# A change to a kernel

A Trainium2 kernel in Tile. Each change is traced through the code before it is run; then its result is given, and at the end why.

## The inputs

From the reference program:

~~~python
D_MODEL = 1024
BATCH = 1
SEQ = 512
DEPTH = 2
CHUNK = 64
HEAD_DIM = 64
N_HEADS_A = 8
N_IDX_HEADS = 8
D_IDX = 64
TOPK_MAX = 256
Q_BLOCK = 128
N_HEADS_B = 8
N_PAST_CHUNKS = 8
BAND = (N_PAST_CHUNKS + 1) * CHUNK
REL_LO = -(CHUNK - 1)
REL_HI = 256
N_REL = REL_HI - REL_LO + 1
ROT_DIM = HEAD_DIM // 4
ROPE_THETA = 500000.0
D_FF = -(-8 * D_MODEL // (3 * 256)) * 256
EPS = 1e-6
W_A = N_HEADS_A * HEAD_DIM
W_B = N_HEADS_B * HEAD_DIM
INDEX_SCALE = (D_IDX ** -0.5) * (N_IDX_HEADS ** -0.5)
IN_SIZES = (W_A, HEAD_DIM, HEAD_DIM, N_IDX_HEADS * D_IDX, D_IDX, N_IDX_HEADS,
            W_B, W_B, W_B, D_MODEL, D_MODEL)
D_IN = sum(IN_SIZES)
kernel_name = 'chunk_causal_hybrid_dsa_band_attention_block'
_drawn_inputs = setup_inputs
def setup_inputs(seed: int = 0) -> dict:
    key = jax.random.key(seed)
    ks = jax.random.split(key, 20)
    f32 = jnp.float32
    D = D_MODEL
    nrm = lambda k, shape, scale: jax.random.normal(k, shape, f32) * scale
    x = nrm(ks[0], (BATCH, SEQ, D), 1.0)
    c = nrm(ks[1], (BATCH, D), 1.0)
    offset = jax.random.randint(ks[2], (BATCH, 1), 0, 4096, dtype=jnp.int32)
    positions = (offset + jnp.arange(SEQ, dtype=jnp.int32)[None, :]).astype(jnp.int32)
    return {
        'x': x,
        'c': c,
        'positions': positions,
        'w_ada': nrm(ks[3], (DEPTH, D, 6 * D), 0.5 * D ** -0.5),
        'b_ada': nrm(ks[4], (DEPTH, 6 * D), 0.02),
        'g_mix': 1.0 + nrm(ks[5], (DEPTH, D), 0.02),
        'w_in': nrm(ks[6], (DEPTH, D, D_IN), D ** -0.5),
        'b_in': nrm(ks[7], (DEPTH, D_IN), 0.02),
        'qn_a': 1.0 + nrm(ks[8], (DEPTH, HEAD_DIM), 0.02),
        'kn_a': 1.0 + nrm(ks[9], (DEPTH, HEAD_DIM), 0.02),
        'qn_b': 1.0 + nrm(ks[10], (DEPTH, HEAD_DIM), 0.02),
        'kn_b': 1.0 + nrm(ks[11], (DEPTH, HEAD_DIM), 0.02),
        'rel_bias': nrm(ks[12], (DEPTH, N_HEADS_B, N_REL), 0.1),
        'w_oa': nrm(ks[13], (DEPTH, W_A, D), W_A ** -0.5),
        'w_ob': nrm(ks[14], (DEPTH, W_B, D), W_B ** -0.5),
        'w_out': nrm(ks[15], (DEPTH, D, D), D ** -0.5),
        'g_ffn': 1.0 + nrm(ks[16], (DEPTH, D), 0.02),
        'w_gu': nrm(ks[17], (DEPTH, D, 2 * D_FF), D ** -0.5),
        'w_down': nrm(ks[18], (DEPTH, D_FF, D), D_FF ** -0.5),
    }
def setup_inputs(seed=0):
    import zlib
    import numpy as np
    out = dict(_drawn_inputs(seed))
    spreads = {}
    factors = {'g_mix': 8.0,
     'b_in': 6.628,
     'qn_a': 8.0,
     'kn_a': 8.0,
     'qn_b': 8.0,
     'kn_b': 8.0,
     'rel_bias': 8.0,
     'g_ffn': 6.64}
    for name, (base, spread) in spreads.items():
        noise = np.random.default_rng([zlib.crc32(name.encode()), seed]).standard_normal(out[name].shape)
        drawn = base * np.exp(spread * noise) if base else spread * noise
        out[name] = jnp.asarray(drawn.astype(out[name].dtype))
    for name, factor in factors.items():
        out[name] = (out[name] * factor).astype(out[name].dtype)
    return out
~~~

## The kernel

This version passes the check below. Parts that the changes do not touch are left out, as marked.

~~~python
import bisect
import heapq
from contextlib import ExitStack
import numpy as np
import concourse.bass as bass
import concourse.tile as tile
from concourse import mybir
from concourse._compat import with_exitstack
F32 = mybir.dt.float32
F32R = mybir.dt.float32r
I32 = mybir.dt.int32
AF = mybir.ActivationFunctionType
OP = mybir.AluOpType
# ... lines 14 to 17 left out
KC = D // 128
TB = L // 128
# ... lines 20 to 36 left out
PE_ADA = (8, 9, 10)
CONC = (0, 1)
PAIRED = (1,)
EARLY_GATE = True
# ... lines 41 to 51 stand in the diff
        pass
def weave(main, side, ratio, lead=0.0):
    done, spent, due = False, 0.0, lead
    for cost in main:
        spent += cost
        while not done and spent >= due:
            step = next(side, None)
            if step is None:
# ... lines 60 to 92 left out
    shape = []
# ... lines 94 to 106 left out
    def bitcast(self, dt):
        return View(self.tile, self.v, self.how + (("bitcast", (dt,), {}),))
# ... lines 109 to 133 left out
class StandIn(View):
    def __init__(self, pool, shape, dt, name, tag, bufs, psum):
        shape = tuple(shape)
        if shape not in GEOM:
            GEOM[shape] = np.empty(shape, np.int8)
        self.base = GEOM[shape]
        self.F = self.base.size // shape[0]
        super().__init__(self, self.base, ())
        self.pool, self.args, self.kw = pool, (list(shape), dt), dict(name=name)
# ... lines 143 to 148 stand in the diff
        if self.made is None:
            self.made = self.pool.tile(*self.args, **self.kw)
        return self.made
class Node:
    __slots__ = ("i", "eng", "calls", "busy", "lat", "pred", "after", "succ", "port", "kind", "nbytes", "rank", "start", "left",
                 "ready", "done", "hold", "gap")
class Program:
    def __init__(self, nc):
        self.nodes, self.slots, self.open, self.last = [], {}, None, None
        self.kept, self.idle, self.far, self.hold, self.gap = {}, False, False, 0.0, 0.0
        self.eng = {"PE": nc.tensor, "DVE": nc.vector, "ACT": nc.scalar, "POOL": nc.gpsimd, "SP": nc.sync}
    def pool(self, pool, psum=False):
        return StandInPool(self, pool, psum)
# ... lines 162 to 170 left out
        n.pred, n.after, n.succ, n.port, n.kind, n.nbytes = set(), set(), [], False, "", 0
        n.hold, n.gap = self.hold, self.gap
# ... lines 173 to 180 left out
    def add(self, eng, method, args, kw):
# ... lines 182 to 187 left out
        n.calls.append((method, args, kw))
        writes = [args[0]] if isinstance(args[0], View) else []
        reads = [a for a in args[1:] if isinstance(a, View)]
        for k, a in kw.items():
            if isinstance(a, View):
                (writes if k == "accum_out" else reads).append(a)
        busy, lat, port = cost(eng, method, writes, reads, args, kw)
        n.lat = n.busy + lat
        n.busy += busy
        n.port |= port
        if method == "dma_start":
            w = (writes + reads)[0]
# ... lines 200 to 206 stand in the diff
        if eng == "PE" and kw.get("tile_position") is not None:
            n.kind = "tiled"
        for a in reads:
            self.touch(n, a, False)
        for a in writes:
            self.touch(n, a, True)
    def touch(self, n, a, write):
        t = a.tile
        box = a.box()
        if not t.users or t.users[-1] != n.i:
            t.users.append(n.i)
# ... lines 218 to 229 left out
    def order(self):
# ... lines 231 to 240 left out
        for tiles in self.slots.values():
            used = [t for t in tiles if t.users]
            for k, t in enumerate(used):
                w = AHEAD.get(t.tag, 1)
# ... lines 245 to 247 left out
        for n in nodes:
            if n.eng == "SP":
                if n.kind == "copy":
# ... lines 251 to 257 stand in the diff
            for t in tiles:
                for x in t.users:
                    ends.setdefault(x, []).append(t)
        spaces = {key: [(0.0, s) for s in range(tiles[0].bufs)] for key, tiles in self.slots.items()}
        for n in nodes:
            n.after -= n.pred
            assert all(p < n.i for p in n.pred | n.after)
            n.left, n.ready = len(n.pred) + len(n.after), n.hold
            for p in n.pred:
                nodes[p].succ.append((n.i, True))
            for p in n.after:
                nodes[p].succ.append((n.i, False))
# ... lines 270 to 277 left out
        sums = [[nodes[x] for x in t.users] for tiles in self.slots.values() for t in tiles if t.tag == "wa"]
        sums = [u for u in sums if len(u) == 2 and u[1].eng == "DVE"]
# ... lines 280 to 286 left out
        kind = ""
# ... lines 288 to 292 left out
        while len(out) < len(nodes):
# ... lines 294 to 300 left out
            for e in self.eng:
# ... lines 302 to 328 left out
                if e == "PE":
# ... lines 330 to 333 left out
                    kind = n.kind
# ... lines 335 to 352 left out
                for s, data in n.succ:
# ... lines 354 to 360 left out
                    m.ready = max(m.ready, r)
                    m.left -= 1
                    if not m.left:
                        heapq.heappush(coming, (m.ready, s))
        return out
    def issue(self):
        def real(a):
            return a.real() if isinstance(a, View) else a
        for i in self.order():
            n = self.nodes[i]
            e = self.eng[n.eng]
            for method, args, kw in n.calls:
                getattr(e, method)(*[real(a) for a in args], **{k: real(a) for k, a in kw.items()})
HOP, MARGIN, COLD, EARLIEST = 0.06, 0.25, 6.5, 20.0
AHEAD = {}
LATE = {"ada": 3.2, "far": 4.0}
EARLY = 5
def cost(eng, method, writes, reads, args, kw):
    n = max(a.free() for a in writes + reads)
    if method == "dma_start":
        return (0.5 if eng == "SP" else 1.2), 2.2, False
    if eng == "PE":
# ... lines 383 to 385 left out
        if kw.get("tile_position") is not None:
# ... lines 387 to 390 left out
    on_psum = any(a.tile.psum for a in reads)
    half = 0.11 if on_psum and writes and writes[0].v.shape[0] == 64 else 0.0
# ... lines 393 to 408 left out
    elif method in ("tensor_scalar", "tensor_copy", "memset"):
# ... lines 410 to 435 left out
class StandInPool:
    def __init__(self, program, pool, psum):
        self.program, self.pool, self.psum = program, pool, psum
    def tile(self, shape, dt, name=None, tag=None, bufs=1):
        t = StandIn(self.pool, shape, dt, name, tag, bufs, self.psum)
        if tag is not None:
            same = self.program.slots.setdefault((id(self.pool), tag), [])
            t.key = (id(self.pool), tag)
            same.append(t)
        return t
@with_exitstack
def trunk(ctx, tc, xT_d, cT_d, pos_d, wada_d, wadaT_d, cols_d, wmisc_d, wy_d, bmisc_d, by_d, wg_d, qk16_d, relb_d, wo_d, wout_d,
          wgu_d, wdn_d, out_d):
    nc = tc.nc
    prog = Program(nc)
    V, S, G, T, Q = (prog.engine(e) for e in ("DVE", "ACT", "POOL", "PE", "SP"))
    const = ctx.enter_context(tc.tile_pool(name="const", bufs=1))
    wts = ctx.enter_context(tc.tile_pool(name="wts", bufs=3))
    work = ctx.enter_context(tc.tile_pool(name="work", bufs=2))
    small = ctx.enter_context(tc.tile_pool(name="small", bufs=4))
# ... lines 456 to 461 stand in the diff
    PAIRS = ("kA", "kB")
    UB = {"qA": 8, "kA": 1, "kB": 4, "qB": 4, "vb": 4, "sx": TUNE["sx"], "pt": 8, "wk": 3, "yo": 8}
    PB = {"pj": 4, "s": 2, "t": 1, "y": 1}
    def unit(tag, dt=F32):
        return work.tile([128, 512], dt, name="u_" + tag, tag=tag, bufs=UB[tag])
    def unit2(tag, dt=F32):
        return work.tile([128, 2, 512], dt, name="u_" + tag, tag=tag, bufs=UB[tag])
    def two(tag, dt=F32):
# ... lines 470 to 472 left out
        return unit(tag, dt), unit(tag, dt)
    def unit4(dt=F32):
        return work.tile([128, TB, 512], dt, name="u_z", tag="z", bufs=1)
    def ps(tag):
        return psum.tile([128, 512], F32, name="p_" + tag, tag=tag, bufs=PB[tag])
# ... lines 478 to 482 left out
    def sm(tag, w, bufs=4):
        return small.tile([128, w], F32, name="s_" + tag, tag=tag, bufs=bufs)
    HALF = (slice(0, 256), slice(256, 512))
# ... lines 486 to 498 left out
    G.affine_select(idn, idn, pattern=[[1, 128]], compare_op=OP.is_equal, fill=0.0, base=0, channel_multiplier=-1)
# ... lines 500 to 509 left out
        prog.gap = 1.4 if a == 2 else 0.0
# ... lines 511 to 516 left out
        prog.idle = True
        for _ in range(n):
            T.matmul(p[:, 0:128], idn, a[:, 0:128], start=True, stop=True)
        prog.idle = False
# ... lines 521 to 547 left out
        G.tensor_tensor(cs, cs, cs, op=OP.mult)
# ... lines 549 to 565 left out
        V.tensor_scalar(i, r.bitcast(I32), 1, None, op0=OP.logical_shift_right)
        V.tensor_scalar(y.bitcast(I32), i, -1.0, RSQRT_SEED, op0=OP.mult, op1=OP.add)
        for _ in range(3):
# ... lines 569 to 573 left out
    def ada(l, blocks, ws=None):
        for i, b in enumerate(blocks):
            if ws is None:
                w = wts.tile([128, 1024], F32, name="w_ada", tag="wa", bufs=2)
            else:
                w = ws[i]
            Q.dma_start(w, wada_d[l, b])
            V.tensor_tensor_reduce(w, w, cb, 1.0, col(l, "bada")[:, b:b + 1], op0=OP.mult, op1=OP.add,
                                   accum_out=mod[l][:, b:b + 1])
# ... lines 583 to 588 stand in the diff
    apart = [False, 0]
    pace = [0.0, 0.0]
    def queue_ada(l, blocks):
        pending.extend((l, b) for b in blocks)
    def flush_ada(l, last):
        while any(x == (l, last) for x in pending):
            a, b = pending.pop(0)
            ada(a, [b])
    def tick():
        pace[1] = pace[1] + pace[0] if pending else 0.0
        while pending and pace[1] >= 1.0:
            pace[1] -= 1.0
            a, b = pending.pop(0)
            ada(a, [b])
    def operand():
        t = wts.tile([128, 2, 1024], F32R, name="w_hl", tag="w2", bufs=WB["w2"])
# ... lines 605 to 613 stand in the diff
            G.dma_start(hi[:, :n], src)
            S.activation(lo[:, :n], hi[:, :n].bitcast(F32), AF.Copy, scale=-1.0)
            G.dma_start(lo[:, :n], src, accum_op=OP.add)
            return hi, lo
        raw = wts.tile([128, 1024], F32, name="w_raw", tag="wr", bufs=WB["wr"])
        Q.dma_start(raw[:, :n], src)
        hi, lo = operand()
        S.activation(hi[:, :n], raw[:, :n], AF.Copy)
        if pool is None:
            pool = mode[0]
        e = G if pool and nw[0] % pool == pool - 1 else V
        nw[0] += 1
        e.tensor_tensor(lo[:, :n], raw[:, :n], hi[:, :n].bitcast(F32), op=OP.subtract)
        return hi, lo
# ... lines 628 to 633 left out
    def norm_tiles():
        return [(work.tile([128, 512], F32R, name="h_hi", tag="hh", bufs=KC),
                 work.tile([128, 512], F32R, name="h_lo", tag="hl", bufs=KC)) for k in range(KC)]
    def norm_gain(l, nm, scn):
        g = sm("g", KC, 2)
        V.scalar_tensor_tensor(g, modcol(l, scn, 0, KC), 1.0, col(l, nm), op0=OP.add, op1=OP.mult)
        return g
    def norm_scale(rb, c):
# ... lines 642 to 652 left out
        S.activation(rb[:, c], pr[:, 0:c.stop - c.start], AF.Copy)
        yield 1.0
    def norm_apply(l, g, shn, rb, hs, ks, c, ts=None, tag="sx"):
        for k in ks:
            hi, lo = hs[k][0][:, c], hs[k][1][:, c]
            t = unit(tag)[:, 0:c.stop - c.start] if ts is None else ts[k][:, c]
            V.scalar_tensor_tensor(t, xT[:, k, c], g[:, k:k + 1], rb[:, c], op0=OP.mult, op1=OP.mult)
            S.activation(hi, t, AF.Identity, bias=modcol(l, shn, k))
            V.scalar_tensor_tensor(lo, t, modcol(l, shn, k), hi.bitcast(F32), op0=OP.add, op1=OP.subtract)
    def tblk(h, t):
        return tuple(a[:, t * 128:(t + 1) * 128] for a in h)
    def y_group(hs, l, g, pp, k0=0, k1=4, ts=range(TB), ws=None):
# ... lines 665 to 671 stand in the diff
                hi, lo = ws[kp]
            for j in range(2):
                k = 2 * kp + j
                w = (hi[:, j * 512:(j + 1) * 512], lo[:, j * 512:(j + 1) * 512])
                for t in ts:
                    mm3(pp[t], tblk(hs[k], t), w, k == 0, k == KC - 1)
                    yield 0.65
    def misc_group(hs, l, pm, k0=0, k1=2, ts=range(TB), ws=None):
        for kp in range(k0, k1):
            if kp not in ws:
                ws[kp] = weights(wmisc_d[l, :, kp * 800:(kp + 1) * 800], 800)
            w = ws[kp][0].both
            for j in range(4):
                k = 4 * kp + j
                c = slice(j * 200, (j + 1) * 200)
                for t in ts:
                    xh, xl = tblk(hs[k], t)
                    parts = [(pm[t][:, 0:400], xh, w[:, :, c]), (pm[t][:, 0:200], xl, w[:, 0, c])]
# ... lines 690 to 693 left out
    def x_block(w, hs, p, cost=0.65):
        n = len(hs)
        for k in range(n):
            mm3(p, w[k] if isinstance(w, list) else tuple(a[:, k * 128:(k + 1) * 128] for a in w), hs[k], k == 0, k == n - 1)
            yield cost
    def weights_in(src, n, homes):
        raw = wts.tile([128, 1024], F32, name="w_raw", tag="wr", bufs=WB["wr"])
        Q.dma_start(raw[:, :n], src)
        parts = []
        for o, tag in zip(range(0, n, 512), homes):
            c = slice(0, min(512, n - o))
            hi, lo = (work.tile([128, 512], F32R, name=t, tag=t, bufs=2) for t in tag) if "relw" in tag else two(tag[0], F32R)
# ... lines 706 to 709 left out
    def bias(src, off, n):
        b = work.tile([128, 512], F32, name="bias", tag="bias", bufs=1)[:, 0:n]
        Q.dma_start(b, bass.AP(tensor=src.tensor, offset=src.offset + off, ap=[[0, 128], [1, n]]))
        return b
    def rope(z, n, cg, sg, e):
        sh = [128, TB, n, 16]
        a, b = (unit("sx")[:, 0:TB * n * 16].rearrange("p (t h d) -> p t h d", t=TB, h=n) for _ in range(2))
# ... lines 717 to 719 left out
                            sg[:, :, None, 8 * j:8 * j + 8].to_broadcast([128, TB, n, 8]), op=OP.mult)
        e.tensor_tensor(a, z16, cg[:, :, None, :].to_broadcast(sh), op=OP.mult)
        e.tensor_tensor(z16, a, b, op=OP.add)
# ... lines 723 to 728 stand in the diff
            sq = unit("sx")
            S.activation(sq, z[:, t, :], AF.Square)
            V.tensor_reduce(r[:, t * H:(t + 1) * H], sq.rearrange("p (h d) -> p h d", h=H), axis=AX.X, op=OP.add)
        r = rsqrt_sum(r, TB * H)
        return r.rearrange("p (t h) -> p t h", t=TB)
    def q_stacks(z, heads, tag, out, cost, off=0):
        for i in range(0, len(heads), 2):
            p = bank("s")
            with prog.atom():
                for t in range(TB):
                    T.transpose(p[:, t * 128:(t + 1) * 128], z[:, t, off + i * 64:off + (i + 2) * 64], idn)
            halves = (slice(0, 64), slice(64, 128))
# ... lines 741 to 747 left out
    def k_dup(zs, tag, out, key, cost, colm=None):
# ... lines 749 to 752 left out
        both = unit2(tag, F32R)
        hi, lo = both[:, 0, :], both[:, 1, :]
# ... lines 755 to 772 left out
    def attend(l, pairs, qs, ks, vs, add, scale, tag, out, lag, more=None, items=None, vcol=None):
# ... lines 774 to 777 left out
        def pt_place(pr, qb, j):
            key, at = {0: (("a", j), 384), 1: ("b", 256 * j), 2: (("a", j), 0), 3: (("c", j), 0)}[qb]
# ... lines 780 to 782 left out
        for i in range(len(items) + lag + TUNE["av"][l] + 1):
            if i < len(items):
# ... lines 785 to 791 left out
                bias = add(h, qb)
                if qb == 0:
                    V.tensor_tensor(s[:, :n], p[:, n:2 * n], bias, op=OP.add)
                    bias = s[:, :n]
# ... lines 796 to 808 left out
            if late and i >= late[0][0] + TUNE["av"][l]:
                pr = late.pop(0)[1]
                both = ((pr - 1, ps("y")), (pr, ps("pj"))) if more else ((pr, ps("y")),)
# ... lines 812 to 829 left out
            if lag <= i < len(items) + lag:
# ... lines 831 to 833 left out
                pt = bank("t")
# ... lines 835 to 842 left out
    def scaled_tiles():
        return [unit("pt") for _ in range(KC - 1)] + [work.tile([128, 512], F32, name="relw", tag="relw", bufs=TUNE["relw"])]
    hs = norm_tiles()
    rb = unit("pt")
    hy = scaled_tiles() if 0 in PAIRED else None
    g0 = sm("g0", KC, 1)
# ... lines 849 to 851 left out
    def ada_load(k):
        tag = "yo" if k % 2 else "kB"
        for j, b in enumerate((8 + k, k)):
            if k == 0 or j == 0:
                blk[b] = two(tag)
                src = wadaT_d[PE_ADA.index(b)] if b in PE_ADA else wada_d[0, b]
# ... lines 858 to 863 left out
    both = const.tile([128, 1], F32, name="both")
# ... lines 865 to 867 left out
        ws = blk.pop(b)
# ... lines 869 to 876 left out
        elif b in PE_ADA:
# ... lines 878 to 905 left out
    def raw_load(src, n):
        raw = wts.tile([128, 1024], F32, name="w_raw", tag="wr", bufs=WB["wr"])
        Q.dma_start(raw[:, :n], src)
        return raw
    def split(raw, n, tag=None, part=1024):
# ... lines 911 to 914 left out
        elif tag is None:
            both = operand()
# ... lines 917 to 956 left out
    prog.hold = TUNE["hold_p"]
    V.tensor_copy(posr, pos)
    prog.hold = 0.0
# ... lines 960 to 964 left out
    V.tensor_scalar(turns, ang, INV_2PI, MAGIC, op0=OP.mult, op1=OP.add)
# ... lines 966 to 970 left out
    S.activation(cs, ang, AF.Sin, scale=0.5)
# ... lines 972 to 976 left out
    pp = [ps(t) for t in ("s", "s", "t", "y")]
    for k in range(KC):
        hi, lo = hs[k]
# ... lines 980 to 1007 left out
        for t in range(TB):
            xh, xl = tblk(hs[k], t)
            if t in CONC:
                parts = [(pm[t], xh, w[:, :, c]), (pm[t][:, 0:200], xl, w[:, 0, c])]
            else:
                parts = [(pm[t], xh, w[:, 0, c]), (pm[t], xh, w[:, 1, c]), (pm[t], xl, w[:, 0, c])]
            first = k == 0 and (t in CONC or t % 2 == 0)
# ... lines 1015 to 1026 left out
    for l in range(DEPTH):
        qk16 = qk16t[:, l]
        bgh = sm("bgh", 16, 1)
        prog.hold = 0.0 if l else TUNE["hold_c"]
# ... lines 1031 to 1044 left out
        prog.hold = 0.0
# ... lines 1046 to 1055 left out
        Q.dma_start(bm, bass.AP(tensor=bmisc_d.tensor, offset=bmisc_d.offset + l * 200, ap=[[0, 128], [1, 200]]))
# ... lines 1057 to 1112 left out
        def normalised(half, z):
            r = head_scale(z)
            kds = []
            for t in range(TB):
                kd = unit("yo")
# ... lines 1118 to 1121 left out
                for h in range(4, 8):
                    S.activation(z3[:, h, :], z3[:, h, :], AF.Copy, scale=r[:, t, h:h + 1])
                kds.append(kd)
            kq[half] = z, kds
        def kq_group(half):
            pp = [ps("pj") for _ in range(TB)]
# ... lines 1128 to 1136 stand in the diff
        if l in PAIRED:
            V.tensor_tensor(vcol, col(l, "bv"), col(l, "bkq"), op=OP.add)
        fa, fb = [], []
        def pair_operands():
            dsh = sm("dsh", 4, 1)
            V.tensor_tensor(dsh, modcol(l, "sh_m", 4, 4), modcol(l, "sh_m", 0, 4), op=OP.subtract)
            for k in range(4):
# ... lines 1144 to 1152 left out
                S.activation(hi[:, HALF[1]], y[:, HALF[1]], AF.Copy)
                V.tensor_tensor(lo[:, HALF[1]], y[:, HALF[1]], hi[:, HALF[1]].bitcast(F32), op=OP.subtract)
                fb.append((hi, lo))
                hi, lo = unit("yo", F32R), unit("yo", F32R)
                S.activation(hi, x, AF.Copy)
                S.activation(lo, hi.bitcast(F32), AF.Copy, scale=-1.0)
                G.dma_start(lo, x, accum_op=OP.add)
                fa.append((hi, lo))
            for k in range(4):
                y, (hi, lo) = hy[k + 4], fb[k]
                S.activation(hi[:, HALF[0]], y[:, HALF[0]], AF.Copy)
                S.activation(lo[:, HALF[0]], hi[:, HALF[0]].bitcast(F32), AF.Copy, scale=-1.0)
# ... lines 1165 to 1212 stand in the diff
                        mm3(pp[t], lhs(j, t), ws[j], start and j == 0, j == 3, skip_group_check=True)
                        yield 0.65
# ... lines 1215 to 1251 stand in the diff
        def rel(h):
            if h in (2, 3):
                w = unit("qA")
            elif h < 6:
                w = work.tile([128, 512], F32, name="relw", tag="relw", bufs=TUNE["relw"])
# ... lines 1257 to 1260 left out
            prog.far = True
            Q.dma_start(w, relb_d[l, h])
            prog.far = False
# ... lines 1264 to 1274 left out
        def branch_b(half):
            heads = list(range(4 * half, 4 * half + 4))
# ... lines 1277 to 1281 left out
            yield from attend(l, [heads[0:2], heads[2:4]], qbs, kbs, lambda h, c: vb[c][:, 64 * h:64 * h + 64], add,
                              lambda h, qb: -1.0, "yo", yb, TUNE["lag_b"][l],
                              vcol=[vcol[:, 2 * half + i:2 * half + i + 1] for i in range(2)] if l in PAIRED else None)
        qa = {}
        def qa_group():
            pp = [ps("pj") for _ in range(TB)]
# ... lines 1288 to 1296 stand in the diff
            rope(z.rearrange("p t (h d) -> p t h d", h=H), H, tabs[0][0], tabs[0][1], V)
            qa["z"], qa["r"] = z, rn
        ka, qs = {}, {}
        def stacks_a():
            dup(0)
            yield from k_dup(dups(0), "kA", ka, 0, TUNE["st_a"][l], colA)
            while "z" not in qa:
                yield 0.3
            yield from q_stacks(qa["z"], list(range(H)), "kB", qs, TUNE["st_a"][l])
        def branch_a():
            yield from attend(l, [(2 * i, 2 * i + 1) for i in range(4)], qs, {h: ka[0] for h in range(H)},
# ... lines 1308 to 1310 left out
                              lambda: work.tile([128, 512], F32, name="relw", tag="relw", bufs=TUNE["relw"]),
                              [(pr, qb, j) for p in (0, 2) for qb in range(TB) for pr in (p, p + 1) for j in range(2)])
        mB, ta = [], [acc] if l == 0 and EARLY_GATE else []
        def out_b():
            spare[0] = True
            for n in range(8):
                if n % 2 == 0:
                    wo = weights(wo_d[l, 1, n // 2], 1024)
                p = ps("pj")
                yield from x_block(tuple(a[:, (n % 2) * 512:(n % 2 + 1) * 512] for a in wo), yb, p)
                m = unit("qB" if n < 4 else "vb")
                S.activation(m, p, AF.Copy)
                mB.append(m)
        def gate(which, ns):
            spare[0] = True
            for n in ns:
# ... lines 1327 to 1333 stand in the diff
                    V.scalar_tensor_tensor(mB[n], tg, 1.0, mB[n], op0=OP.add, op1=OP.mult)
                else:
                    ta.append(tg)
        def vb_group():
            pp = [ps("pj") for _ in range(TB)]
            yield from y_group(hs, l, 3, pp)
            b = bias(by_d, l * 2560 + 1536, 512)
            vb.extend(unit("vb") for _ in range(TB))
            y_evac(pp, b, vb)
        def first():
            if l not in PAIRED:
                yield from kq_group(0)
                yield from vb_group()
                return
            z = unit4()
            vb.extend(unit("vb") for _ in range(TB))
            yield from pair_group(1, 3, z, vb)
            normalised(0, z)
        if l in PAIRED:
            pair_operands()
        g2, g3 = TUNE["g2"][l], TUNE["g3"][l]
# ... lines 1355 to 1365 left out
        apart[0] = False
# ... lines 1367 to 1372 left out
        for n in range(8):
            if n % 2 == 0:
                wo = weights(wo_d[l, 0, n // 2], 1024)
            p2 = ps("pj")
            run(x_block(tuple(a[:, (n % 2) * 512:(n % 2 + 1) * 512] for a in wo), ya, p2))
# ... lines 1378 to 1380 left out
            hi, lo = (mu[2 * n], mu[2 * n + 1]) if mu[2 * n] is not None else two("kB" if n < 4 else "qB", F32R)
            S.activation(hi, m, AF.Copy, scale=0.5)
            V.scalar_tensor_tensor(lo, m, 0.5, hi.bitcast(F32), op0=OP.mult, op1=OP.subtract)
            mg.append((hi, lo))
        def residual(p, n, c, gt):
            V.scalar_tensor_tensor(xT[:, n, c], p, modcol(l, gt, n), xT[:, n, c], op0=OP.mult, op1=OP.add)
        def split(hi, lo, x):
# ... lines 1388 to 1394 stand in the diff
            residual(p, n, FULL, "gt_m")
            sumsq(n)
        ws = {5: weights(wout_d[l, 5], 1024, 0)}
        for n, homes in ((6, (("pt", "pt"), ("pt", "pt"))), (7, (("kA", "kA"), ("relw", "relw")))):
# ... lines 1399 to 1401 left out
        hs = norm_tiles()
        rb = unit("pt")
        def out_half(c):
            for n in (5, 6, 7):
                p = ps("pj")[:, 0:256]
                yield from x_block(ws[n], [(a[:, c], b[:, c]) for a, b in mg], p, 0.33)
                residual(p, n, c, "gt_m")
                sumsq(n, c)
        def norm_half(g, shn, c, ks=range(KC)):
            yield from norm_scale(rb, c)
            norm_apply(l, g, shn, rb, hs, ks, c, hx)
        hx = [unit("qA") for _ in range(KC)]
        run(out_half(HALF[0]))
# ... lines 1415 to 1420 stand in the diff
        aa = []
        def a_tiles(f):
            if len(aa) == f:
                tags = names[2 * f:2 * f + 2]
                aa.append(two(tags[0], F32R) if tags[0] == tags[1] else tuple(unit(t, F32R) for t in tags))
            return aa[f]
        def gate_up(fs, c):
            n = c.stop - c.start
            hc = [(a[:, c], b[:, c]) for a, b in hs]
            for f in fs:
                if f not in wgu:
                    wgu[f] = weights(wgu_d[l, f], 1024)
                p = ps("pj")[:, 0:n]
# ... lines 1434 to 1445 left out
        b11, b21, b22 = ([(a[:, c], b[:, c]) for a, b in hs[k:k + 4]] for k, c in ((0, HALF[0]), (4, HALF[0]), (4, HALF[1])))
        t1, t2, t3, t4 = [], [], [], []
        def fast_operands():
# ... lines 1449 to 1451 left out
            for k in range(4):
# ... lines 1453 to 1459 left out
                for x, (u, v) in ((a, (t1, t3)), (b, (t4, t2))):
                    hi, lo = (unit(tags.pop(0), F32R) for _ in range(2))
                    S.activation(hi, x, AF.Copy)
                    if len(t1) + len(t2) >= 6:
                        V.tensor_tensor(lo, x, hi.bitcast(F32), op=OP.subtract)
                    else:
                        S.activation(lo, hi.bitcast(F32), AF.Copy, scale=-1.0)
                        G.dma_start(lo, x, accum_op=OP.add)
                    u.append((hi[:, HALF[0]], lo[:, HALF[0]]))
                    v.append((hi[:, HALF[1]], lo[:, HALF[1]]))
# ... lines 1470 to 1475 stand in the diff
            Q.dma_start(wu, wgu_d[l, FC + f])
            A, B = slice(0, 512), slice(512, 1024)
            w0 = operand()
            split(w0[0][:, A], w0[1][:, A], wg[:, A])
            s3 = work.tile([128, 512], F32, name="bias", tag="bias", bufs=1)
# ... lines 1481 to 1484 left out
            w1 = operand()
# ... lines 1486 to 1490 left out
            w3 = tuple(work.tile([128, 512], F32R, name="relw", tag="relw", bufs=2) for _ in range(2)) if f % 2 else two("kA", F32R)
            split(*w3, wg[:, B])
            def product(p, w, o, x, start):
                for j in range(4):
                    mm3(p, tuple(a[:, o + j * 128:o + (j + 1) * 128] for a in w), x[j], start and j == 0, j == 3,
                        skip_group_check=True)
# ... lines 1497 to 1526 left out
        def down(n, c, ws, f0, f1, home=None):
            p = ps("pj")[:, 0:c.stop - c.start]
            m = 8 if f0 == 0 else 7
            for i, c0 in enumerate(range(f0, f1, m)):
                if i * m == len(ws):
                    src = wdn_d[l, n, :, c0 * 128:(c0 + m) * 128]
# ... lines 1533 to 1549 left out
        def down_operands():
            homes = ["hh", "hl"] * 8 + ["pt"] * 8 + ["kA"] * 2 + ["yo"] * 2
            def home():
# ... lines 1553 to 1569 left out
        def down_fast(n):
            w = KH * 128
            ga, gb = (wts.tile([128, 1024], F32, name="w_raw", tag="wr", bufs=WB["wr"])[:, 0:w] for _ in range(2))
# ... lines 1573 to 1576 left out
            def parts(x):
                hi, lo = (t[:, 0:w] for t in operand())
                split(hi, lo, x)
                return [(hi[:, j:j + 128], lo[:, j:j + 128]) for j in range(0, w, 128)]
# ... lines 1581 to 1588 left out
            def product(p, ws, x, start=True):
                for j in range(KH):
                    mm3(p, ws[j], x[j], start and j == 0, j == KH - 1, skip_group_check=True)
            lower = [[(h[:, HALF[i]], o[:, HALF[i]]) for h, o in aa[f:f + KH]] for f, i in
                     ((FS, 0), (FS + KH, 0), (FS + KH, 1))]
            b11, b21, b22 = lower
# ... lines 1595 to 1620 left out
            product(re, parts(gb), b22)
            residual(re, n, HALF[1], "gt_f")
            if l == DEPTH - 1:
                Q.dma_start(out_d[:, n + 1, :], xT[:, n + 1, :])
                for h in HALF:
                    Q.dma_start(out_d[:, n, h], xT[:, n, h])
            else:
                sumsq(n)
                sumsq(n + 1)
        pace[0] = len(pending) / 53.6
        for f in range(3, FS):
# ... lines 1632 to 1641 stand in the diff
        for n in pairs:
            down_fast(n)
        for n in range(pairs[-1] + 2, 7 if l + 1 == DEPTH else 6):
            run(down(n, FULL, [], FS, FC))
        if l + 1 < DEPTH:
            flush_ada(l + 1, 15)
            g = norm_gain(l + 1, "gmix", "sc_m")
            hs_next, rb = norm_tiles(), unit("pt")
            hy = scaled_tiles() if l + 1 in PAIRED else None
        ws, w6 = [], []
# ... lines 1652 to 1659 left out
        hs, l0 = hs_next, l
# ... lines 1661 to 1664 left out
        pp = [ps("pj") for _ in range(TB)]
# ... lines 1666 to 1715 left out
def kernel(**inputs):
# ... lines 1717 to 1720 left out
    args = [nc.dram_tensor(f"in_{k}", arrays[k].shape, mybir.dt.from_np(arrays[k].dtype), kind="ExternalInput").ap()
# ... lines 1722 to 1728 left out
~~~

## The check

Each version is built for the chip and then run in the instruction-level simulator with its race detector on. The run must end, and the outputs must be finite and agree with the reference within bounds. A version can fail by a data race, a semaphore race, a deadlock, NaN or inf, wrong values, a read of memory that it has not written, or a refusal by the build. The simulator fills memory that was never written with NaN and refuses most reads of bytes that still belong to an earlier tile. Tile gives a tile its slot at its first write; tiles of one tag take their slots in the order in which the code first writes them, while other ready work may be reordered; a deadlock over slots is found when the kernel is built.

## Change 1, to the kernel above

~~~diff
--- before.py
+++ after.py
@@ -41,11 +41,11 @@
 ADA_ORDER = ("sh_m", "sc_m", "gt_m", "sh_f", "sc_f", "gt_f")
 TUNE = {
     "r1": [2.457, 2.666], "l1": [6.778, 5.112], "r2": [0.571, 1.214], "l2": [1.07, 1.1], "r3": [2.13, 1.539],
-    "l3": [3.46, 5.943], "r4": [1.3, 1.3], "l4": [20.0, 12.2], "lag_a": [3, 4], "lag_b": [3, 2], "av": [2, 2], "g2": [3, 0],
+    "l3": [3.46, 5.943], "r4": [1.3, 1.3], "l4": [20.0, 12.2], "lag_a": [3, 4], "lag_b": [3, 2], "av": [2, 2], "g2": [3, 1],
     "st_i": [0.836, 1.128], "st_b": [0.92, 0.673], "st_a": [0.839, 1.198], "topk": [0.842, 0.691], "s": [0.107, 0.174],
     "warm": [2, 3, 5, 4], "warm_c": 3, "warm2": 0, "hold_c": 20.0, "hold_p": 15.6, "ada3": 1.109, "ada4": 1.22,
     "ada5": 1.305, "ada_ffn": 53.622, "wr": 3, "w2": 3, "relw": 2, "sx": 4, "spare_s": 2, "spare_t": 2, "pool_mix": 0,
-    "pool_ffn": 0, "n1": 2.185, "n2": 2.4, "n3": 2.505, "n4": 2.196, "nb": 0.715, "ada_rank": 0.5, "kq": 3, "g3": [3, 6],
+    "pool_ffn": 0, "n1": 2.185, "n2": 2.4, "n3": 2.505, "n4": 2.196, "nb": 0.715, "ada_rank": 0.5, "kq": 3, "gp": 2, "hold_a": 0.0, "late1": 0, "late4": 0, "ch": 5, "g3": [3, 6],
 }
 def run(gen):
     for _ in gen:
@@ -143,6 +143,7 @@
         if tag is not None:
             pass
         self.tag, self.bufs, self.psum, self.made = tag, bufs, psum, None
+        self.dram = name is not None and name.startswith("dram")
         self.seen = []
         self.users = []
     def get(self):
@@ -200,7 +201,9 @@
             n.nbytes = 4 * w.v.size
             if w.tile.tag == "wa":
                 n.kind = "ada"
-            elif reads:
+            elif any(a.tile.dram for a in writes):
+                n.kind = "spill"
+            elif any(not a.tile.dram for a in reads):
                 n.kind = "copy"
             elif self.far:
                 n.kind = "far"
@@ -251,7 +254,7 @@
                     continue
                 if len(loads) >= EARLY:
                     n.after.add(loads[-EARLY])
-                if n.kind != "ada":
+                if n.kind not in ("ada", "spill"):
                     loads.append(n.i)
         ends = {}
         for tiles in self.slots.values():
@@ -456,6 +459,7 @@
     psum = ctx.enter_context(tc.tile_pool(name="psum", bufs=1, space=bass.MemoryType.PSUM))
     const, wts, work, small = (prog.pool(p) for p in (const, wts, work, small))
     psum = prog.pool(psum, True)
+    dram = prog.pool(ctx.enter_context(tc.tile_pool(name="dram", bufs=1, space=bass.MemoryType.DRAM)))
     ctx.enter_context(tc.manual_schedule(engines={mybir.EngineType.PE, mybir.EngineType.DVE, mybir.EngineType.Activation,
                                                   mybir.EngineType.Pool, mybir.EngineType.SP}))
     WB = {"wr": TUNE["wr"], "w2": TUNE["w2"]}
@@ -583,6 +587,44 @@
     def modcol(l, nm, k, n=1):
         b = ADA_ORDER.index(nm) * 8 + k
         return mod[l][:, b:b + n]
+    sums, chores = {}, []
+    def queue_sums(l, g0, g1):
+        store = dram.tile([128, 2, 4, 1024], F32, name=f"dram{l}{g0}", tag=f"dram{l}{g0}", bufs=1)
+        def make(i, k, first, second):
+            d = sums[l, g0, i, k] = store[:, k, i, :]
+            Q.dma_start(d, first())
+            G.dma_start(d, second(), accum_op=OP.add)
+        for k in range(2):
+            b11, b12, b21, b22 = (wy_d[l, g, j + k] for g, j in ((g0, 0), (g1, 0), (g0, 2), (g1, 2)))
+            for i, u, v in ((0, lambda b=b11: b, lambda b=b12: b), (2, lambda b=b12: b, lambda b=b22: b),
+                            (1, lambda b=b22: b, lambda k=k: sums[l, g0, 0, k]),
+                            (3, lambda b=b21: b, lambda k=k: sums[l, g0, 1, k])):
+                chores.append(lambda a=(i, k, u, v): make(*a))
+    ready = {}
+    def queue_parts(key, src):
+        def make(i):
+            if not i:
+                ready[key] = [dram.tile([128, 2, 512], F32R, name=f"dram{key}{j}", tag=f"dram{key}{j}", bufs=1) for j in range(2)]
+            c = slice(512 * i, 512 * i + 512)
+            w = wts.tile([128, 2, 512], F32R, name="parts", tag="parts", bufs=1)
+            G.dma_start(w[:, 0, :], src()[:, c])
+            S.activation(w[:, 1, :], w[:, 0, :].bitcast(F32), AF.Copy, scale=-1.0)
+            G.dma_start(w[:, 1, :], src()[:, c], accum_op=OP.add)
+            Q.dma_start(ready[key][i], w)
+        for i in range(2):
+            chores.append(lambda i=i: make(i))
+    def parts_of(key):
+        tick()
+        t = operand()
+        for i in range(2):
+            Q.dma_start(t[0].both[:, :, 512 * i:512 * i + 512], ready[key][i])
+        return t
+    def any_weights(key, src, *a):
+        return parts_of(key) if key in ready else weights(src, 1024, *a)
+    def chore(n):
+        for c in chores[:n]:
+            c()
+        del chores[:n]
     nw = [0]
     mode = [TUNE["pool_mix"]]
     pending = []
@@ -605,9 +647,9 @@
         hi, lo = t[:, 0, :], t[:, 1, :]
         hi.both = t
         return hi, lo
-    def weights(src, n, pool=None):
+    def weights(src, n, pool=None, plain=False):
         tick()
-        if apart[0]:
+        if apart[0] and not plain:
             apart[1] += 1
             own = apart[1] % 4 < 3
             hi, lo = operand() if own else (wts.tile([128, 1024], F32R, name=n, tag="wr", bufs=3) for n in ("w_hi", "w_lo"))
@@ -665,7 +707,7 @@
         spare[0] = False
         for kp in range(k0, k1):
             if ws is None or kp not in ws:
-                hi, lo = weights(wy_d[l, g, kp], 1024)
+                hi, lo = any_weights(f"y{l}{g}{kp}", wy_d[l, g, kp])
                 if ws is not None:
                     ws[kp] = hi, lo
             else:
@@ -723,6 +765,11 @@
     def y_evac(pp, b, dst):
         for t in range(TB):
             V.tensor_tensor(dst[t], pp[t], b, op=OP.add)
+    def y_late(pp, l, g, z):
+        for t in range(TB):
+            S.activation(z[:, t, :], pp[t], AF.Copy)
+            G.dma_start(z[:, t, :], bass.AP(tensor=by_d.tensor, offset=by_d.offset + l * 2560 + 512 * g,
+                                            ap=[[0, 128], [1, 512]]), accum_op=OP.add)
     def head_scale(z):
         r = sm("hr", TB * H, 1)
         for t in range(TB):
@@ -1128,9 +1175,12 @@
             yield from y_group(hs, l, 1 + half, pp, 0, TUNE["kq"] if half and l in PAIRED else 0)
             apart[0] = half == 1
             yield from y_group(hs, l, 1 + half, pp, TUNE["kq"] if half and l in PAIRED else 0)
-            b = bias(by_d, l * 2560 + 512 * (1 + half), 512)
             z = unit4()
-            y_evac(pp, b, [z[:, t, :] for t in range(TB)])
+            if half and l in PAIRED and TUNE["late1"]:
+                y_late(pp, l, 1 + half, z)
+            else:
+                b = bias(by_d, l * 2560 + 512 * (1 + half), 512)
+                y_evac(pp, b, [z[:, t, :] for t in range(TB)])
             normalised(half, z)
         kq, vb, yb, ya = {}, [], [], []
         vcol = sm("vcol", 4, 1)
@@ -1165,48 +1215,16 @@
                 G.dma_start(lo[:, HALF[0]], y[:, HALF[0]], accum_op=OP.add)
         def pair_group(g0, g1, z, v):
             spare[0] = False
-            def raw(g, k, home):
-                if home == "qB":
-                    x = [unit(home), unit(home)]
-                elif home == "relw":
-                    x = [work.tile([128, 512], F32, name="relw", tag="relw", bufs=TUNE["relw"]) for _ in range(2)]
-                else:
-                    x = wts.tile([128, 1024], F32, name="w_raw", tag=home, bufs=WB.get(home, 2))
-                    x = [x[:, 0:512], x[:, 512:1024]]
-                    if home == "wr":
-                        Q.dma_start(x[0].tile, wy_d[l, g, k])
-                        return x
-                for i in range(2):
-                    Q.dma_start(x[i], wy_d[l, g, k, :, i * 512:(i + 1) * 512])
-                return x
-            def parts(xs):
-                ws = []
-                for x in xs:
-                    hi, lo = operand()
-                    for o, u in zip((0, 512), x):
-                        S.activation(hi[:, o:o + 512], u, AF.Copy)
-                        V.tensor_tensor(lo[:, o:o + 512], u, hi[:, o:o + 512].bitcast(F32), op=OP.subtract)
-                        ws.append((hi[:, o:o + 512], lo[:, o:o + 512]))
-                return ws
-            def added(xs, g, k0):
-                for k, x in enumerate(xs):
-                    for i, u in enumerate(x):
-                        G.dma_start(u, wy_d[l, g, k0 + k, :, i * 512:(i + 1) * 512], accum_op=OP.add)
-            def apart_parts(g, k0):
+            def parts(src):
                 ws = []
                 for k in range(2):
-                    for i in range(2):
-                        hi, lo = unit("pt", F32R), unit("pt", F32R)
-                        src = wy_d[l, g, k0 + k, :, i * 512:(i + 1) * 512]
-                        G.dma_start(hi, src)
-                        S.activation(lo, hi.bitcast(F32), AF.Copy, scale=-1.0)
-                        G.dma_start(lo, src, accum_op=OP.add)
-                        ws.append((hi, lo))
+                    hi, lo = weights(src(k), 1024)
+                    ws += [(hi[:, o:o + 512], lo[:, o:o + 512]) for o in (0, 512)]
                 return ws
-            def combine(xs, ys, op):
-                for x, y in zip(xs, ys):
-                    for u, v in zip(x, y):
-                        V.tensor_tensor(u, u, v, op=op)
+            def block(g, k0):
+                return parts(lambda k: wy_d[l, g, k0 + k])
+            def added(i):
+                return parts(lambda k: sums[l, g0, i, k])
             def product(pp, lhs, ws, start=True):
                 for j in range(4):
                     for t in range(2):
@@ -1215,37 +1233,28 @@
             def of(xs, k0, t0):
                 return lambda j, t: tblk(xs[k0 + j], t0 + t)
             r1, r2 = [ps("pj") for _ in range(2)], [ps("pj") for _ in range(2)]
-            b11 = [raw(g0, 0, "wr"), raw(g0, 1, "wr")]
-            b12 = [raw(g1, 0, "qB"), raw(g1, 1, "qB")]
-            added(b12, g0, 0)
-            b22 = [raw(g1, 2, "wr"), raw(g1, 3, "relw")]
             b = bias(by_d, l * 2560 + 512 * g0, 512)
-            yield from product(r1, of(hs, 0, 0), parts(b11))
+            yield from product(r1, of(hs, 0, 0), block(g0, 0))
             for t in range(2):
                 V.tensor_tensor(v[t], r1[t], b, op=OP.add)
-            r4 = [ps("t"), ps("y")]
-            yield from product(r4, of(fb, 0, 2), parts(b12))
-            combine(b12, b22, OP.add)
-            yield from product(r2, of(fa, 0, 0), parts(b12))
+            yield from product(r2, of(fa, 0, 0), added(1))
             for t in range(2):
                 V.tensor_tensor(v[t], v[t], r2[t], op=OP.subtract)
-            for x, y in zip(b11, b12):
-                for u, w in zip(x, y):
-                    V.tensor_tensor(u, w, u, op=OP.subtract)
             r3 = [ps("pj") for _ in range(2)]
-            yield from product(r3, of(fa, 0, 2), parts(b11))
+            yield from product(r3, of(fa, 0, 2), added(2))
             for t in range(2):
                 V.tensor_tensor(v[2 + t], v[t], r3[t], op=OP.add)
-            w21 = apart_parts(g0, 2)
-            added(b12, g0, 2)
-            yield from product(r1, of(hs, 4, 0), w21, False)
+            yield from product(r1, of(hs, 4, 0), block(g0, 2), False)
             for t in range(2):
                 V.tensor_tensor(z[:, t, :], r1[t], b, op=OP.add)
+            r4 = [ps("t"), ps("y")]
+            yield from product(r4, of(fb, 0, 2), added(0))
+            for t in range(2):
                 V.tensor_tensor(v[2 + t], r4[t], v[2 + t], op=OP.subtract)
-            yield from product(r3, of(hs, 4, 2), parts(b12), False)
+            yield from product(r3, of(hs, 4, 2), added(3), False)
             for t in range(2):
                 V.tensor_tensor(z[:, 2 + t, :], r3[t], v[t], op=OP.add)
-            yield from product(r4, of(fb, 0, 0), parts(b22), False)
+            yield from product(r4, of(fb, 0, 0), block(g1, 2), False)
             for t in range(2):
                 V.tensor_tensor(v[t], r4[t], v[t], op=OP.subtract)
         last = []
@@ -1288,9 +1297,12 @@
             yield from y_group(hs, l, 4, pp)
             while l in PAIRED and len(qbs) < H:
                 yield 0.3
-            b = bias(by_d, l * 2560 + 2048, 512)
             z = unit4()
-            y_evac(pp, b, [z[:, t, :] for t in range(TB)])
+            if l in PAIRED and TUNE["late4"]:
+                y_late(pp, l, 4, z)
+            else:
+                b = bias(by_d, l * 2560 + 2048, 512)
+                y_evac(pp, b, [z[:, t, :] for t in range(TB)])
             r = head_scale(z)
             rn = small.tile([128, TB, H], F32, name="rqn", tag="rqn", bufs=1)
             V.tensor_scalar(rn, r, -1.0, None, op0=OP.mult)
@@ -1327,7 +1339,8 @@
                 if l == which == n == 0 and EARLY_GATE:
                     continue
                 p = ps("pj")
-                yield from x_block(weights(wg_d[l, 8 * which + n], 1024), hs, p)
+                plain = l in PAIRED and which == 0 and n < TUNE["gp"]
+                yield from x_block(any_weights(f"g{l}{8 * which + n}", wg_d[l, 8 * which + n], None, plain), hs, p)
                 tg = unit("sx" if which else "qA")
                 S.activation(tg, p, AF.Tanh, bias=bgh[:, 8 * which + n:8 * which + n + 1], scale=0.5)
                 if which:
@@ -1388,7 +1401,9 @@
             S.activation(hi, x, AF.Copy)
             V.tensor_tensor(lo, x, hi.bitcast(F32), op=OP.subtract)
         apart[0] = False
+        prog.hold = TUNE["hold_a"] if l in PAIRED else 0.0
         flush_ada(l, 23)
+        prog.hold = 0.0
         for n in range(0, 5):
             p = ps("pj")
             run(x_block(weights(wout_d[l, n], 1024), mg, p))
@@ -1415,6 +1430,12 @@
         weave(out_half(HALF[1]), norm_half(g, "sh_f", HALF[0]), 1.0, TUNE["n1"])
         pace[0] = 0.0
         if l + 1 < DEPTH:
+            if l + 1 in PAIRED:
+                queue_sums(l + 1, 1, 3)
+                for k in range(TUNE["kq"], 4):
+                    queue_parts(f"y{l + 1}2{k}", lambda k=k, m=l + 1: wy_d[m, 2, k])
+                for n in range(8):
+                    queue_parts(f"g{l + 1}{n}", lambda n=n, m=l + 1: wg_d[m, n])
             queue_ada(l + 1, [b for k in range(8) for b in (8 + k, k)] + list(range(16, 48)))
         names = [t for t, n in (("kB", 8), ("qB", 4), ("vb", 4), ("qA", 8), ("kB", 8), ("qB", 4),
                                 ("vb", 4), ("wk", 3), ("yo", 1)) for _ in range(n)]
@@ -1470,6 +1491,8 @@
         zt = unit4()
         def gate_up_fast(f):
             tick()
+            if f >= 3 + TUNE["ch"]:
+                chore(2)
             wg = wts.tile([128, 1024], F32, name="w_raw", tag="wr", bufs=WB["wr"])
             wu = zt[:, 2 * (f % 2):2 * (f % 2) + 2, :].rearrange("p a b -> p (a b)")
             Q.dma_start(wg, wgu_d[l, f])
@@ -1632,10 +1655,12 @@
             gate_up_fast(f)
         flush_ada(l, 47)
         for n in range(8):
+            chore(1)
             run(down(n, FULL, [], 0, FS))
         for f in range(FS, FC):
             gate_up_fast(f)
         pairs = ((4,),(4,6))[l]
+        chore(len(chores))
         down_operands()
         for n in range(pairs[0]):
             run(down(n, FULL, [], FS, FC))
~~~

### Trace

1. Hunks in diff order.
 - `TUNE`: `g2[1]` 0→1; new keys `gp`, `hold_a`, `late1`, `late4`, `ch`.
 - `StandIn.dram`: flag taken from the name.
 - `add` and `order`: new SP kind "spill", left out of `loads`.
 - A DRAM pool named `dram`.
 - `queue_sums`, `queue_parts`, `parts_of`, `any_weights`, `chore`: DRAM tiles `[128,2,4,1024]` F32 and `[128,2,512]` F32R, SBUF tag "parts" (1 buffer), operand tag "w2".
 - `weights`: `plain` argument.
 - `y_group` and `gate`: use `any_weights`.
 - `y_late`, `kq_group`, `qa_group`: alternative bias path.
 - `pair_group`: operands come from the stored sums; `r4` (banks "t", "y") moves later.
 - `hold` around `flush_ada(l, 23)`.
 - Chore queueing, and three draining places in the FFN.

2. Switches. `late1` and `late4` are 0, so `y_late` never runs. The bias load only moves after `unit4()`; it is still written by `Q.dma_start(b, ...)` before `y_evac` reads it. `hold_a` is 0.0, so that hold changes nothing.

3. Are the stored sums the right ones? For k=0 the chores are: i=0, b11 then +b12; i=2, b12 then +b22; i=1, b22 then + sum 0; i=3, b21 then + sum 1. The old code formed b12+b11 for `r4`, then that +b22 for `r2`, then that minus b11 (b12+b22) for `r3`, then the three-term sum + b21 for the second part of `r3`. The new calls `added(0)`, `added(1)`, `added(2)`, `added(3)` match in that order. The lambdas bind `b=` and `k=` as defaults, so k=1 does not leak into k=0. `sums[l, g0, 0, k]` is looked up when called, after chore i=0 has stored it. Values agree.

4. Does the PSUM order in `pair_group` hold? `r1` starts with `block(g0, 0)`, is read into `v`, continues with `False` on `block(g0, 2)`, and is read into `z`. `r4` is now created just before `product(r4, of(fb, 0, 2), added(0))`, whose start flag is true. It is read with `r4[t] - v[2+t]`, after `v[2+t]` was set from `r3`, and then continues with b22 for `v[t] = r4 - v[t]`. The `z[:, 2+t, :]` line reads `v[t]` before that last update, as it did. `r3` can take the "pj" banks that `r2` gives up after its subtraction. Holding "t" and "y" for a shorter time adds no slot cycle here.

5. Are all chores done before layer 1? The count is 2·4 sums plus (1 + 8)·2 parts, with `kq` = 3 giving only `y123`: 26. `gate_up_fast` runs two per call from f=8, the `down` loop one per trip, and `chore(len(chores))` drains the rest before `down_operands()`. At l=1 the queue is empty and nothing is queued again. Every key has both halves: `make(0)` creates the two DRAM tiles and writes the first, `make(1)` writes the second. So `ready` is filled before `parts_of` reads it.

6. Accumulating DMAs. `Q.dma_start(d, first())` is followed by `G.dma_start(d, second(), accum_op=OP.add)` on the same bytes. The Trainium skill's DMA page says the queue gives no order here and a completion wait is needed. `d` is a view of a tile, recorded by `self.touch(n, a, True)` in the program and as a pool tile by Tile, so the wait is generated. The accumulation is on the GpSimd queue, as that page requires. The i=1 read of sum 0 is also a tile access. No race shows.

7. Slots. The single "parts" buffer is written by G, S, G and read by the spill; the next chore's first write can wait on that spill, which depends on nothing later. `parts` in `pair_group` takes two operands of three, with raws in "wr". No cycle appears. "parts" adds 2·512·4 = 4096 bytes per partition; the full SBUF total cannot be formed from the printed lines.

8. Are the new DMAs legal for their engines? The candidates are those with an F32R destination.
 - `G.dma_start(w[:, 0, :], src()[:, c])`: F32 to F32R, on GpSimd.
 - `G.dma_start(w[:, 1, :], ..., accum_op=OP.add)`: GpSimd.
 - `Q.dma_start(ready[key][i], w)`: source `wts.tile([128, 2, 512], F32R, ...)`, destination `dram.tile([128, 2, 512], F32R, ...)`, issued from SP.
 - `Q.dma_start(t[0].both[:, :, 512 * i:512 * i + 512], ready[key][i])`: F32R DRAM tile into `operand()`, whose tile is `[128, 2, 1024], F32R`, issued from SP.
 
 The question is whether F32R to F32R counts as a plain copy. The Trainium skill's "DMA: Bandwidth & Descriptors" says that a cast during DMA is tied to GpSimd at build time, and that a float32r source is read as float32, so a float32r destination always casts. Equal declared types therefore do not help: both SP transfers are casts.

9. Does something turn these views into F32 first? Neither line has `.bitcast(F32)`, though the activation between them does: `w[:, 0, :].bitcast(F32)`. `issue` passes `a.real()` and the arguments straight to the engine method. `Q` is `prog.engine("SP")`, which maps to `nc.sync`. The printed SP weight loads go into F32 tiles such as `w_raw`; printed loads into F32R, as in `weights` under `apart`, go through `G`. Lines 182 to 187 of `add` are left out, and nothing printed retargets the engine.

10. Is the path reached? `queue_parts` is called at l=0, because 1 is in `PAIRED`, for `y123` and `g10` to `g17`. Step 5 shows all its chores run, so `Q.dma_start(ready[key][i], w)` is issued 18 times, independent of schedule. The layer-1 gate then adds the loads in `parts_of`.

11. Remaining places. The "copy" test becomes `any(not a.tile.dram for a in reads)`; a load from a DRAM tile is thus not a copy and joins `loads`, while output stores still read SBUF and stay "copy". `plain` only bypasses the `apart` path, and gates 0 to 7 of layer 1 come from `ready` anyway. These close.

12. Weighing. The arithmetic, ordering and slots hold on the printed lines. The first obstacle is the SP queue carrying DMAs into float32r destinations, a cast which that queue may not do; it is met while building, before any simulation. What remains uncertain is whether the builder treats F32R to F32R strictly as stated. The forecast is a refusal by the build.

Verdict before the run: the build refuses it (chance of passing: 27 in 100).

### Result

The version was refused by the build.

~~~text
ValueError: only gpsimd can initiate dmas that cast (dtypes that differ, or float32r to float32r), but attempted to cast in_=AP(tensor=Tile(name='parts_92', shape=VecI64([128, 2, 512]), dtype=dt.float32r, base_partition=0, manual_sbuf_range=None, manual_base_name=None, donated_from=None), offset=0, ap=[[1024, 128], [512, 2], [1, 512]], const_val=None, runtime_checks=(), dep_tracking_offset=None) to out=AP(tensor=Tile(name='dramy1230_5300', shape=VecI64([128, 2, 512]), dtype=dt.float32r, base_partition=0, manual_sbuf_range=None, manual_base_name=None, donated_from=None), offset=0, ap=[[1024, 128], [512, 2], [1, 512]], const_val=None, runtime_checks=(), dep_tracking_offset=None)
  line 1750, in kernel: trunk(tc, *args, out)
  line 1701, in trunk: prog.issue()
  line 376, in issue: getattr(e, method)(*[real(a) for a in args], **{k: real(a) for k, a in kw.items()})
~~~

## Trying a fix

Step 8 found this: `parts_92` to `dramy1230_5300`, both float32r with pattern [[1024, 128], [512, 2], [1, 512]], is the SP spill in `queue_parts`, raised at line 376 in `issue`. The SP reload in `parts_of` has the same slip, so both transfers need the GpSimd queue.

~~~diff
--- before.py
+++ after.py
@@ -611,5 +611,5 @@
             S.activation(w[:, 1, :], w[:, 0, :].bitcast(F32), AF.Copy, scale=-1.0)
             G.dma_start(w[:, 1, :], src()[:, c], accum_op=OP.add)
-            Q.dma_start(ready[key][i], w)
+            G.dma_start(ready[key][i], w)
         for i in range(2):
             chores.append(lambda i=i: make(i))
@@ -618,5 +618,5 @@
         t = operand()
         for i in range(2):
-            Q.dma_start(t[0].both[:, :, 512 * i:512 * i + 512], ready[key][i])
+            G.dma_start(t[0].both[:, :, 512 * i:512 * i + 512], ready[key][i])
         return t
     def any_weights(key, src, *a):
~~~

GpSimd may cast, and converting values already in float32r again should leave them alone. Dependencies still follow the same tiles, so spill, reload and buffer reuse keep their waits. The new load on that queue is 18 spills and up to 18 reloads. The refusal came at this call, before the rest of the build and any simulation, so an SBUF total over the limit from the 4096-byte "parts" buffer, or a fault in the DRAM accumulations, could still be hidden. A pass is more likely than not. Chance of passing: 70 in 100.

The patched version was refused by the build.

~~~text
ValueError: Not enough space for pool "small" with 5.75 kb per partition, max_allocated=0 in MemoryType.SB. There was 2.125 kb per partition left
  Pool allocated at kernel.py:458
  line 1750, in kernel: trunk(tc, *args, out)
~~~

### A second try, on top of the first

The first fault is gone: no cast is refused, and a space fault that it hid now shows. Pool "small" needs 5.75 kb per partition and 2.125 kb is left, a shortage of 3.625 kb. The change's `queue_parts` gives `wts` a new tag "parts" with one buffer of 2·512·4 = 4096 bytes, 4 kb. Without that tag 6.125 kb would be left, enough by 0.375 kb, so no shorter buffer of any use fits. The tile must live in existing storage. The "wr" tag suits: its tiles are `[128, 1024]`, also 4096 bytes, and `weights` already puts F32R tiles there. Chores start between whole `gate_up_fast` and `down` calls, where the raws of earlier calls should have had their last uses. A "w2" operand would fit too, but holds twice the bytes.

~~~diff
--- before.py
+++ after.py
@@ -607,5 +607,5 @@
                 ready[key] = [dram.tile([128, 2, 512], F32R, name=f"dram{key}{j}", tag=f"dram{key}{j}", bufs=1) for j in range(2)]
             c = slice(512 * i, 512 * i + 512)
-            w = wts.tile([128, 2, 512], F32R, name="parts", tag="parts", bufs=1)
+            w = wts.tile([128, 2, 512], F32R, name="parts", tag="wr", bufs=WB["wr"])
             G.dma_start(w[:, 0, :], src()[:, c])
             S.activation(w[:, 1, :], w[:, 0, :].bitcast(F32), AF.Copy, scale=-1.0)
~~~

Sharing "wr" adds no bytes, so "small" gets its 5.75 kb out of 6.125 kb. The new risk is the slot order of "wr": 18 more tiles enter a ring of three, each freed by its spill, which waits on nothing later in the code. Raws kept alive over a chore in all three slots, in a left-out line, could break this, but none is printed. The DRAM accumulations and reloads are still unsimulated. A pass is likely. Chance of passing: 77 in 100.

The patched version passed the check.

The runs confirm both faults: GpSimd may carry the transfers, and reusing "wr" frees the space; the patched version was not run on a chip. The patch cures the fault. It gives up SP for spills and reloads, and the chores' own buffer. "both transfers need the GpSimd queue": float32 views at both ends would serve too. "must live in existing storage": shrinking another tag would also do. "should have had their last uses" rested on left-out lines.

## Why change 1 failed

The Trainium skill's DMA page ties casts during DMA to GpSimd and reads a float32r source as float32, so a float32r destination casts whatever the source. Before the change, the printed SP loads whose tile is also printed went into F32 tiles, and the printed loads into F32R went through `G`.

The second rule is one of space: each tag takes its number of buffers times its largest tile, and the SBUF pools share what a partition has. A tile of equal size in an existing tag adds nothing.

On a chip. The build refuses this version, so no program exists and nothing reaches a chip.

The trace in hindsight. Step 8 decided it: it listed the new DMAs with float32r destinations, and saw that equal declared types do not make a plain copy. Steps 9 and 10 closed the ways out, with no bitcast on either SP line and 9 keys of 2 halves, hence 18 stores. The count of 26 chores in step 5 also holds.

One detail of step 9 is wrong, without effect on the forecast: the activation with the bitcast stands above both SP lines, between the two GpSimd DMAs of `make`, not between the SP lines.

Step 9 rested partly on left-out lines of `add`; the first message settles that nothing there retargets the engine or dtype. It also settles the doubt in step 12 about strictness: it says "or float32r to float32r".

Step 7 counted the 4096 bytes of "parts" rightly and left the SBUF total open; that total was the second fault. So "slots hold" in step 12 was too strong for the space they take. The pass of the patched version supports the values and order of steps 3 to 6, though with the spills and reloads on another queue and the chore's tile in another tag.

To carry over. When a change stages float32r tiles through DRAM, check each new DMA's issuing engine against its destination dtype: an SP copy whose destination is float32r counts as a cast even when the source is float32r, unless both ends are viewed as float32. Count a new SBUF tag's bytes as well: where the total cannot be formed, leave the space open as a possible second fault.
